# A change to a kernel

A Trainium2 kernel in raw Bass. Each change is traced through the code before it is run; then its result is given, and at the end why.

## The inputs

From the reference program:

~~~python
D_MODEL = 1024
BATCH = 1
SEQ = 512
DEPTH = 1
N_META = 16
ATT_HEADS = 8
ATT_HEAD_DIM = D_MODEL // 16
ATT_WIDTH = ATT_HEADS * ATT_HEAD_DIM
KV_LATENT = D_MODEL // 8
IDX_HEADS = 4
IDX_DIM = D_MODEL // 16
TOPK_MAX = 256
Q_BLOCK = 128
ML_HEADS = 4
ML_V_DIM = D_MODEL // 8
ML_QK_DIM = ML_V_DIM // 2
ML_WIDTH = ML_HEADS * ML_V_DIM
ML_CHUNK = 64
CONV_WIDTH = 4
GATE_SOFTCAP = 15.0
M_INIT = -1e30
D_FF = ((8 * D_MODEL // 3 + 255) // 256) * 256
LN_EPS = 1e-5
IN_SIZES = (ATT_WIDTH, KV_LATENT, IDX_HEADS * IDX_DIM, IDX_DIM, IDX_HEADS,
            2 * ML_HEADS * ML_QK_DIM, ML_WIDTH, ML_WIDTH, ML_HEADS, ML_HEADS)
D_IN = sum(IN_SIZES)
kernel_name = "hymba_dsa_mlstm_macaron_deepnorm"
_drawn_inputs = setup_inputs
def setup_inputs(seed: int = 0) -> dict:
    key = jax.random.key(seed)
    ks = jax.random.split(key, 24)
    beta = (8 * DEPTH) ** -0.25
    f32 = jnp.float32
    def nrm(k, shape, scale):
        return jax.random.normal(k, shape, f32) * scale
    return {
        "x": nrm(ks[0], (BATCH, SEQ, D_MODEL), 1.0),
        "meta_tokens": nrm(ks[1], (N_META, D_MODEL), 1.0),
        "ln1_g": 1.0 + nrm(ks[2], (DEPTH, D_MODEL), 0.02),
        "ln1_b": nrm(ks[3], (DEPTH, D_MODEL), 0.02),
        "ffn1_w_gate": nrm(ks[4], (DEPTH, D_MODEL, D_FF), D_MODEL ** -0.5),
        "ffn1_w_up": nrm(ks[5], (DEPTH, D_MODEL, D_FF), D_MODEL ** -0.5),
        "ffn1_w_down": nrm(ks[6], (DEPTH, D_FF, D_MODEL), D_FF ** -0.5 * beta),
        "w_in": nrm(ks[7], (DEPTH, D_MODEL, D_IN), D_MODEL ** -0.5),
        "w_uk": nrm(ks[8], (DEPTH, ATT_HEADS, ATT_HEAD_DIM, KV_LATENT), ATT_HEAD_DIM ** -0.5),
        "w_uv": nrm(ks[9], (DEPTH, ATT_HEADS, KV_LATENT, ATT_HEAD_DIM), KV_LATENT ** -0.5),
        "kv_norm_g": 1.0 + nrm(ks[10], (DEPTH, KV_LATENT), 0.02),
        "conv_w": nrm(ks[11], (DEPTH, CONV_WIDTH, 2 * ML_HEADS * ML_QK_DIM), CONV_WIDTH ** -0.5),
        "b_igate": nrm(ks[12], (DEPTH, ML_HEADS), 0.1),
        "b_fgate": jnp.linspace(3.0, 6.0, ML_HEADS, dtype=f32)[None, :] + nrm(ks[13], (DEPTH, ML_HEADS), 0.1),
        "ml_norm_g": 1.0 + nrm(ks[14], (DEPTH, ML_WIDTH), 0.02),
        "w_out": nrm(ks[15], (DEPTH, D_MODEL, D_MODEL), D_MODEL ** -0.5 * beta),
        "ln2_g": 1.0 + nrm(ks[16], (DEPTH, D_MODEL), 0.02),
        "ln2_b": nrm(ks[17], (DEPTH, D_MODEL), 0.02),
        "ffn2_w_gate": nrm(ks[18], (DEPTH, D_MODEL, D_FF), D_MODEL ** -0.5),
        "ffn2_w_up": nrm(ks[19], (DEPTH, D_MODEL, D_FF), D_MODEL ** -0.5),
        "ffn2_w_down": nrm(ks[20], (DEPTH, D_FF, D_MODEL), D_FF ** -0.5 * beta),
        "ln3_g": 1.0 + nrm(ks[21], (DEPTH, D_MODEL), 0.02),
        "ln3_b": nrm(ks[22], (DEPTH, D_MODEL), 0.02),
    }
def setup_inputs(seed=0):
    import zlib
    import numpy as np
    out = dict(_drawn_inputs(seed))
    spreads = {}
    factors = {'kv_norm_g': 8.0,
     'b_igate': 64.0,
     'ml_norm_g': 44.838,
     'ln2_g': 2.832,
     'ln2_b': 2.835,
     'ln3_g': 7.568,
     'ln3_b': 7.78}
    for name, (base, spread) in spreads.items():
        noise = np.random.default_rng([zlib.crc32(name.encode()), seed]).standard_normal(out[name].shape)
        drawn = base * np.exp(spread * noise) if base else spread * noise
        out[name] = __import__('jax').numpy.asarray(drawn.astype(out[name].dtype))
    for name, factor in factors.items():
        out[name] = (out[name] * factor).astype(out[name].dtype)
    return out
~~~

## The kernel

This version passes the check below. Parts that the changes do not touch are left out, as marked.

~~~python
from contextlib import ExitStack
import numpy as np
import concourse.bass as bass
from concourse import mybir
F32 = mybir.dt.float32
F32R = mybir.dt.float32r
ALU = mybir.AluOpType
ACT = mybir.ActivationFunctionType
AX = mybir.AxisListType
P = 128
D = 1024
KT = D // P
N_META = 16
SEQ = 512
T = N_META + SEQ
# ... lines 16 to 18 left out
ATT_H, ATT_D, LAT = 8, 64, 128
IDX_H = 4
TOPK = min(256, SEQ // 4)
ML_H, ML_DV = 4, 128
# ... lines 23 to 29 left out
START = [0] + [N_META + P * j for j in range(4)]
ROWS = [N_META] + [P] * 4
NT = len(START)
END = [s + r for s, r in zip(START, ROWS)]
# ... lines 34 to 47 left out
GROUPS = 2 * (NT - 1)
VW = ML_DV + 2
# ... lines 50 to 57 left out
X_LOADS = ((0, 1), (1, 2), (2, 4), (4, 6), (6, 8))
# ... lines 59 to 64 left out
HID0 = {0: 0, 2: FT}
GATE0 = {0: 0, 2: 2}
QUAD0 = {0: 0, 2: 2 * (PAIRS - 1)}
BW = 4 * P
# ... lines 69 to 74 stand in the diff
        def sb(name, shape, dt=F32, scope=ctx):
            return scope.enter_context(nc.sbuf_tensor(name, shape, dt))
        def sem(name):
            return ctx.enter_context(nc.semaphore(name))
        ps = ctx.enter_context(nc.psum_tensor("ps", [P, 8, 512], F32))
# ... lines 80 to 85 left out
        sil = sb("sil", [P, 2, T])
        ht = sb("ht", [P, 2, T])
        ident = sb("ident", [P, P])
# ... lines 89 to 91 left out
        def cols(v, p):
            return halves(v) if p == 0 else v[:, N_META:T]
        def flat(v, p):
            return v if p == 0 else v[:, N_META:T]
        def bank(b, p):
            return pair(b) if p == 0 else ps[:, b, :]
        def moving(v, p):
            if p == 0:
                return [(e, HT, v[:, e * HT:(e + 1) * HT]) for e in range(2)]
            return [(0, SEQ, v[:, N_META:T])]
        def halves(v):
            return v.rearrange("p (b n) -> p b n", b=2)
        def part(v, p, e):
            return v[:, e * HT:(e + 1) * HT] if p == 0 else v[:, N_META + e * HALF_SEQ:N_META + (e + 1) * HALF_SEQ]
        def part_bank(b, p, e):
            return ps[:, b + e, 0:(HT, HALF_SEQ)[p]]
        def parts(v, p):
            return halves(v) if p == 0 else halves(v[:, N_META:T])
        def part_banks(b, p):
            return ps[:, b:b + 2, 0:(HT, HALF_SEQ)[p]]
        split_scope = ExitStack()
        xh = sb("xh", [P, KT, T], F32R, split_scope)
        xl = sb("xl", [P, KT, T], F32R, split_scope)
        with ExitStack() as s:
            hh = sb("hh", [P, FT, T], F32R, s)
            hl = sb("hl", [P, FT, T], F32R, s)
        with ExitStack() as s:
# ... lines 119 to 121 left out
            hraw = sb("hraw", [P, FT, T], F32, s)
        with ExitStack() as s:
            qi = sb("qi", [P, 4, T], F32, s)
# ... lines 125 to 136 stand in the diff
            kvg = sb("kvg", [P, LAT], F32, s)
            bg = sb("bg", [P, 8], F32, s)
            wi = sb("wi", [P, NT, IDX_H], F32, s)
            gates = sb("gates", [P, NT, 36], F32, s)
            parted = sb("parted", [36, 2, T], F32R, s)
            picks = sb("picks", [36, 6 * P], F32R, s)
            tok = sb("tok", [P, NT, 12], F32, s)
            top8 = sb("top8", [P, 2, 8], F32, s)
            keep8 = sb("keep8", [P, 2, 8], F32, s)
            crms = sb("crms", [P, 2, NT], F32, s)
            smax = sb("smax", [P, NT, ATT_H], F32, s)
            nmax = sb("nmax", [P, NT, ATT_H], F32, s)
            rsum = sb("rsum", [P, NT, ATT_H], F32, s)
            rinv = sb("rinv", [P, NT, ATT_H], F32, s)
            bst = sb("bst", [P, ML_H * 4, 6], F32, s)
            mv = sb("mv", [P, ML_H * 4, 2], F32, s)
            mls = sb("mls", [P, 3, ML_H * 4], F32, s)
# ... lines 154 to 158 left out
        def token_block(v, k0, p, e):
            return v[:, k0:k0 + 4, e * HT:(e + 1) * HT] if p == 0 else \
                v[:, k0:k0 + 4, N_META + e * HALF_SEQ:N_META + (e + 1) * HALF_SEQ]
# ... lines 162 to 181 left out
        with ExitStack() as s:
            zrow = sb("zrow", [P, 4, D], F32, s)
            gb = sb("gb", [P, 2, D], F32, s)
        bst3 = sil[:, 0, 0:4 * KT * 6].rearrange("p (j n) -> p j n", j=4)
        mv3 = sil[:, 0, 192:200].rearrange("p (j n) -> p j n", j=4)
        sd3, rstd3 = sil[:, 0, 200:204], sil[:, 0, 204:208]
        SC_OFF = [None] + [sum(END[1:j]) for j in range(1, NT)]
# ... lines 189 to 191 left out
        for G in range(GROUPS):
# ... lines 193 to 197 left out
        st = wt_flat[:, 6 * P + 4 * SEQ:6 * P + 4 * SEQ + 8 * VW].rearrange("p (j c v) -> p j c v", j=4, c=2)
        qi_flat = qi[:, :, :].rearrange("p c t -> p (c t)")
        wts = qi_flat[:, 0:4 * SEQ].rearrange("p (j g q) -> p j g q", j=4, g=ML_H)
        place = (0, 2, 1, 3)
        kw = sil[:, :, :].rearrange("p e t -> p (e t)")[:, 0:1024].rearrange("p (i f) -> p i f", i=4)
        e_arg = sil[0:4, 0, :]
        up = upad[:, :].rearrange("p (c t) -> p c t", c=4)
# ... lines 205 to 211 stand in the diff
        ig_row, lf_row = ht[0:4, 0, :], ht[0:4, 1, :]
        def yml(h):
            return (ht if h < 2 else rows)[:, h % 2, N_META:T]
# ... lines 215 to 217 left out
        cmat = cs[:, :, 0:LAT]
        ki2 = sc[:, 0:NT * P].rearrange("p (j c) -> p j c", j=NT)
# ... lines 220 to 261 left out
        mask_ready = sem("mask_ready")
# ... lines 263 to 268 left out
        ct_turned = sem("ct_turned")
# ... lines 270 to 308 left out
        ql_ready = sem("ql_ready")
        ql_own = sem("ql_own")
        s_done = sem("s_done")
        s_masked = sem("s_masked")
# ... lines 313 to 320 stand in the diff
        y_ready = sem("y_ready")
        yt_turned = sem("yt_turned")
        ya_hi = sem("ya_hi")
        ya_lo = sem("ya_lo")
# ... lines 325 to 362 left out
        def _(sp):
            def load_x(i):
                k0, k1 = X_LOADS[i]
                sp.dma_start(x[:, k0:k1, :], a["x"][:, k0:k1, :]).then_inc(x_in[i], 16)
# ... lines 367 to 388 left out
            def load_gate_up(p, s, f, u):
                slot_free(u, False)
                for m, w in enumerate((a[f"ffn{p // 2 + 1}_w_gate"], a[f"ffn{p // 2 + 1}_w_up"])):
# ... lines 392 to 431 left out
            def load_mixer_params():
# ... lines 433 to 435 left out
                sp.dma_start(kvg[:, :], a["kv_norm_g"].broadcast_to([P, LAT])).then_inc(par_in, 16)
# ... lines 437 to 450 left out
        def _(pool):
            n_pl = [0]
            def link(ins):
                n_pl[0] += 1
                ins.then_inc(pl, 1)
                pool.wait_ge(pl, n_pl[0])
# ... lines 457 to 461 left out
            def x_lo(k, hi_sem, n, done, p):
                pool.wait_ge(hi_sem, n)
                pool.tensor_tensor(flat(xl[:, k, :], p), flat(x[:, k, :], p), flat(xh[:, k, :], p).bitcast(F32), ALU.subtract)\
                    .then_inc(done, 1)
            def sums(p):
# ... lines 467 to 469 left out
                else:
                    pool.wait_ge(nm_spread, ML_H)
                    pool.wait_ge(tok_turned, 1)
                    pool.wait_ge(yml_lo, ML_H)
# ... lines 474 to 477 left out
                def add(m, sq_slot, n):
# ... lines 479 to 481 left out
                    pool.tensor_tensor(ss, ss, flat(sil[:, sq_slot, :], p), ALU.add).then_inc(s["sums_done"], 1)
# ... lines 483 to 495 left out
            def mix_lo(n):
                u = MIX0 + n
                pool.wait_ge(w_hi, u + 1)
                pool.tensor_tensor(wlo[:, u % 2, :], wraw[:, u % 2, :], whi[:, u % 2, :].bitcast(F32), ALU.subtract)\
                    .then_inc(w_lo, 1)
            def mixer():
# ... lines 502 to 515 left out
                pool.memset(v1[:, :, :, ML_DV:VW], 1.0).then_inc(pad_ready, 1)
# ... lines 517 to 524 left out
                for j in range(1, NT):
                    pool.wait_ge(acc_done, 4 * j)
                    d = sc[:, SC_OFF[j] + START[j]:SC_OFF[j] + END[j]]
                    pool.affine_select(out=d, in_=d, compare_op=ALU.is_ge, fill=-MASKED if j == 1 else MASKED, base=0,
                                       pattern=[[-1, P]], channel_multiplier=1).then_inc(idx_masked, 1)
                def causal_mask(j):
                    pool.wait_ge(bias_ready, j)
                    d = sc[:, SC_OFF[j] + START[j]:SC_OFF[j] + END[j]]
                    pool.affine_select(out=d, in_=d, compare_op=ALU.is_ge, fill=UNPICKED, base=0,
                                       pattern=[[-1, P]], channel_multiplier=1).then_inc(mask_ready, 1)
                def decay_mask(h):
                    pool.wait_ge(exp_done, h + 1)
# ... lines 537 to 542 stand in the diff
                    pool.tensor_tensor(parted[32:36, i, N_META:T], row[:, N_META:T], parted[0:4, i, N_META:T].bitcast(F32),
                                       ALU.subtract).then_inc(parted_lo, 1)
                    pool.wait_ge(parted_lo, i + 1)
                pool.wait_ge(w_lo, MIX0 + 5)
# ... lines 547 to 551 left out
                decay_mask(0)
                decay_mask(1)
                causal_mask(2)
                mix_lo(8)
# ... lines 556 to 561 stand in the diff
                    pool.wait_ge(yml_hi, h + 1)
                    pool.tensor_tensor(xl[:, 4 + h, N_META:T], yml(h), xh[:, 4 + h, N_META:T].bitcast(F32),
                                       ALU.subtract)\
                        .then_inc(yml_lo, 1)
                causal_mask(NT - 1)
# ... lines 567 to 572 left out
            for n, q in enumerate(SHARED_ROWS):
# ... lines 574 to 577 left out
        def _(act):
            n_ac = [0]
            def link(ins):
                n_ac[0] += 1
                ins.then_inc(ac, 1)
                act.wait_ge(ac, n_ac[0])
            def hi(u, s, width, late):
                act.wait_ge(raw_in[s], landed(u, s, late))
                act.wait_ge(w_used, u - 1)
                act.activation(whi[:, s, 0:width], wraw[:, s, 0:width], ACT.Copy).then_inc(w_hi, 1)
            def input_hi():
                def x_hi(k):
                    i = [k1 > k for _, k1 in X_LOADS].index(True)
                    act.wait_ge(x_in[i], 16)
                    act.activation(xh[:, k, :], x[:, k, :], ACT.Copy).then_inc(xin_hi, 1)
                def w_first(m):
                    act.wait_ge(first_in[m], 16)
                    act.activation(first_part(whi, m), first_part(wraw, m), ACT.Copy).then_inc(first_hi, 1)
# ... lines 596 to 602 left out
                act.activation(second_parts(whi), second_parts(wraw), ACT.Copy).then_inc(w_hi, 1)
# ... lines 604 to 606 left out
                act.activation(whi[:, 1, 0:HALF_W], wraw[:, 1, 0:HALF_W], ACT.Copy).then_inc(first_hi, 1)
                act.wait_ge(raw_in[1], 32)
                act.activation(whi[:, 1, HALF_W:UW], wraw[:, 1, HALF_W:UW], ACT.Copy).then_inc(w_hi, 1)
            def ffn(p):
                s, u0, late = F[p], UNIT0[p], p > 0
                def hidden(f):
                    act.wait_ge(s["gate_done"], GATE0[p] + f + 1)
                    act.activation(cols(sil[:, f, :], p), bank(4 * f, p), ACT.Silu).then_inc(s["silu_done"], 1)
                def combined_hi(r):
                    act.wait_ge(tsum_ready, 2 * p + r + 1)
                    act.activation(combined(r, p, 0), combined_raw(r, p), ACT.Copy).then_inc(tsum_hi, 1)
                def block_hi(i, g, b):
# ... lines 619 to 624 left out
                    act.activation(block_of(whi, b), block_source(g, b), ACT.Copy).then_inc(*done)
# ... lines 626 to 630 left out
                def snap(i, g, t, e, b):
                    v = (sil, ht)[g]
                    if g == 0:
                        act.wait_ge(s["mul_done"], 2 * i + (HID0[p] + t - 1))
                    act.activation(part(v[:, t, :], p, e), ps[:, 4 * g + b, 0:(HT, HALF_SEQ)[p // 2]], ACT.Copy)\
                        .then_inc(snapped, 1)
                def gate_silu(i, t):
                    act.wait_ge(merged, count4(p, i, 0, 2 + 2 * t))
                    act.activation(flat(sil[:, t, :], p), flat(sil[:, t, :], p), ACT.Silu).then_inc(s["silu_done"], 1)
# ... lines 640 to 723 left out
            def last_rows(t):
                act.wait_ge(z_turned, KT + t)
                act.activation(zrow[:, 2 * t:2 * t + 2, D - P:D], ps[:, 5 + t, 0:HALF_SEQ].rearrange("p (j c) -> p j c", j=2),
                               ACT.Copy).then_inc(z_copied, 1)
                act.wait_ge(var3_done, t + 1)
                act.activation(sd3[:, 2 * t:2 * t + 2], mv3[:, 2 * t:2 * t + 2, 1], ACT.Sqrt).then_inc(sd3_done, 1)
            def copy_rows(m, e):
                act.wait_ge(z_turned, m + 1)
                act.activation(zrow[:, :, bass.ts(m, P)], ps[:, 4 + e, :].rearrange("p (j c) -> p j c", j=4), ACT.Copy)\
                    .then_inc(z_copied, 1)
            def square(p, m, e):
# ... lines 735 to 737 left out
                act.activation(flat(sil[:, e, :], p), flat(x[:, m, :], p), ACT.Square).then_inc(s["sq_done"], 1)
            def norm(p):
                s = F[p]
                for e in range(2):
                    act.wait_ge(s["z_done"], KT + e)
                    act.wait_ge(s["sums_done"], KT)
                    act.activation(part(sil[:, 1, :], p, e), part(x[:, KT - 1, :], p, e), ACT.Square).then_inc(s["sq_done"], 1)
                    act.wait_ge(s["stats_done"], 2 * e + 1)
                    act.activation(part(sil[:, 0, :], p, e), part_bank(4, p, e), ACT.Square).then_inc(s["mu2_done"], 1)
                    act.wait_ge(s["varc_done"], e + 1)
                    act.activation(part(sil[:, 1, :], p, e), part_bank(6, p, e), ACT.Sqrt).then_inc(s["sd_done"], 1)
# ... lines 749 to 766 left out
            def proj_out(n, src, dst, func=ACT.Copy):
                filled(act, n)
                act.activation(dst, src, func).then_inc(proj_evac, 1)
            def mixer():
                for c in range(2):
                    proj_out(c, ps[:, 2 * c, :], qi[:, c, N_META:T])
                hi(MIX0 + 2, 0, UW, False)
                for n, (j0, j1) in ((2, (0, 4)), (3, (4, 5))):
                    filled(act, n)
                    src = ps[:, 4:6, :] if n == 2 else ps[:, 6, 0:256]
                    dst = cs[:, j0:j1, :].rearrange("p j n -> p (j n)")
                    act.activation(halves(dst) if n == 2 else dst, src, ACT.Copy)
                    tiles = src.rearrange("p b (j n) -> p (b j) n", n=256) if n == 2 else src.unsqueeze(1)
                    act.activation(ki2[:, j0:j1, :].rearrange("p j (e c) -> p j e c", e=2),
                                   tiles[:, :, S_KI:S_KI + 64].unsqueeze(2).broadcast_to([P, j1 - j0, 2, 64]), ACT.Copy)\
# ... lines 782 to 786 left out
                act.activation(kit[:, 0:END[3]], ps[:, 4, 0:END[3]], ACT.Copy)
                act.activation(kit[:, END[3]:T], ps[:, 5, 0:P], ACT.Copy).then_inc(ki_ready, 1)
                proj_out(4, ps[:, 0, :], qa[:, 0, N_META:T])
                for k in range(4 * (NT - 1)):
# ... lines 791 to 794 left out
                    src = keys(ROWS[j], END[j], 4 + 2 * (k % 2))
                    dst = like_keys(sil[0:ROWS[j], k % 2, 0:END[j]], END[j])
                    act.activation(dst, src, ACT.Relu).then_inc(relu_done, 1)
                act.wait_ge(gate_in, 1)
                link(act.activation(gate[:, :, :], gate[:, :, :], ACT.Tanh, scale=1.0 / SOFTCAP))
                link(act.activation(gate2[:, :, :], gate[:, :, 4:8], ACT.Exp, scale=-SOFTCAP))
                act.activation(gate2[:, :, :], gate2[:, :, :], ACT.Ln, bias=1.0).then_inc(gate_act, 1)
                proj_out(5, ps[:, 2, :], qa[:, 1, N_META:T])
# ... lines 803 to 808 stand in the diff
                act.activation(parted[:, :, :], wt_flat[0:36, 6 * P:6 * P + 2 * T].rearrange("p (i t) -> p i t", i=2), ACT.Copy)\
                    .then_inc(picks_ready, 1)
                for c in range(2):
                    proj_out(6 + c, ps[:, 2 * c, :], qa[:, 2 + c, N_META:T])
                hi(MIX0 + 5, 1, UW, True)
                for i, row in enumerate((e_arg, lf_row)):
                    act.wait_ge(arg_ready, 1)
                    act.wait_ge(picks_ready, 2)
                    act.activation(parted[0:4, i, N_META:T], row[:, N_META:T], ACT.Copy).then_inc(parted_hi, 1)
# ... lines 818 to 822 left out
                def v_out(n, part):
                    h0 = 2 * (n - 6)
                    if part == 0:
                        proj_out(2 * n, ps[:, 0:2, :].rearrange("p b (j h v) -> p (b j) h v", j=2, h=2),
                                 v1[:, 0:4, h0:h0 + 2, 0:ML_DV])
                    else:
                        proj_out(2 * n + 1, ps[:, 2, 0:256].rearrange("p (h v) -> p h v", h=2),
                                 v1[:, 4, h0:h0 + 2, 0:ML_DV])
                        hi(MIX0 + n + 2, n % 2, UW, True)
                def o_out(use):
                    proj_out(use, ps[:, 2 * (use % 2), :], sg[:, use - 16, N_META:T], ACT.Sigmoid)
                def silu_qk(c):
                    act.wait_ge(conv_done, c + 1)
                    act.activation(qk[:, c, :], qk[:, c, :], ACT.Silu).then_inc(qk_ready, 1)
                def decays(h):
                    act.wait_ge(nm_spread, h + 1)
                    for j in range(1, NT):
# ... lines 840 to 843 left out
                def copy_num(j):
                    for c, b in ((0, 4), (1, 7)):
                        act.wait_ge(num_done, 2 * (j - 1) + c + 1)
                        act.activation(nums[:, c::2, j - 1, :], ps[:, b, 0:2 * VW].rearrange("p (h v) -> p h v", h=2),
                                       ACT.Copy).then_inc(num_copied, 1)
                qk_out(4)
                act.wait_ge(tok_turned, 1)
                tt = ps[:, 6, 0:NT * 96].rearrange("p (j a e) -> p j a e", a=3, e=32)
                act.activation(tok[:, :, 0:4], tt[:, :, 0, 0:4], ACT.Copy, scale=-1.0).then_inc(tok_ready, 1)
# ... lines 853 to 879 left out
                for h in range(QL_DVE, ATT_H):
                    act.wait_ge(ql_done, h + 1)
                    act.activation(ql[:, h, N_META:T], ps[:, 4 + h % 4, :], ACT.Copy).then_inc(ql_ready, 1)
# ... lines 883 to 890 left out
            def mlstm_hi(h):
                act.wait_ge(yml_ready, h + 1)
                act.activation(xh[:, 4 + h, N_META:T], yml(h), ACT.Copy).then_inc(yml_hi, 1)
            def attention():
                def exps(G, qs):
                    j, g = 1 + G // 2, G % 2
                    n = END[j]
                    for q in qs:
                        k = 4 * G + q
                        h = 4 * g + q
                        act.wait_ge(nmax_ready, k + 1)
                        if q == 0 and G >= 2:
                            act.wait_ge(pt_turned, TP0[G - 1])
# ... lines 904 to 918 stand in the diff
                        if G < GROUPS:
# ... lines 920 to 931 stand in the diff
                        act.activation(olt[g], ps[:, 3, :], ACT.Copy).then_inc(ol_ready, 1)
                        if G == 4:
                            hi(MIX0 + 11, 1, UW, True)
# ... lines 935 to 939 left out
                att_hi(NT - 1)
            def att_hi(j):
                act.wait_ge(yt_turned, j)
                act.activation(xh[:, 0:4, START[j]:END[j]], ps[:, 2, :].rearrange("p (c r) -> p c r", c=4),
                               ACT.Copy).then_inc(ya_hi, 1)
# ... lines 945 to 953 left out
            for q in SHARED_ROWS:
                act.wait_ge(centred, q + 1)
                v = half_row(zrow, q)
                act.activation(v, v, ACT.Copy, scale=rstd3[:, q // 2:q // 2 + 1]).then_inc(scaled, 1)
        @block.tensor
        def _(pe):
            def split_product(s, col, k, b, first, last, data, p=0, passes=(0, 1, 2)):
                w_h, w_l = whi[:, s, col:col + P], wlo[:, s, col:col + P]
                a_h, a_l = data
                for n, (w, v) in enumerate(((w_h, a_h), (w_l, a_h), (w_h, a_l))):
# ... lines 964 to 1221 left out
            def mixer():
# ... lines 1223 to 1269 left out
                pe.wait_ge(relu_done, 4 * (NT - 1))
# ... lines 1271 to 1274 left out
                mm.then_inc(ct_turned, 1)
# ... lines 1276 to 1319 left out
                for n in range(N_PROJ, MIX_UNITS):
                    for c in range(2):
# ... lines 1322 to 1326 left out
                        if (n, c) == (N_PROJ, 0):
                            pe.wait_ge(ya_lo, NT - 1)
# ... lines 1329 to 1366 left out
            def state_steps():
                pe.wait_ge(kw_ready, 4)
                pe.wait_ge(proj_evac, 16)
                for i in range(4):
                    for h in range(ML_H):
                        b, o = step_at(i, h // 2)
                        r0 = 64 * (h % 2)
                        mm = pe.matmul(ps[r0:r0 + 64, b, o:o + VW], kw[0:ROWS[i], i, h * 64:(h + 1) * 64],
                                       v1[0:ROWS[i], i, h, :], start=True, stop=True)
                    mm.then_inc(inc_done, 1)
            def scores(j):
# ... lines 1378 to 1381 left out
                for h in range(ML_H):
                    r0 = 64 * (h % 2)
                    mm = pe.matmul(ps[:, 5 + h % 2, (h // 2) * P:(h // 2 + 1) * P], qk[r0:r0 + 64, 2 + h // 2, START[j]:END[j]],
                                   qk[r0:r0 + 64, h // 2, START[j]:END[j]], start=True, stop=True)
                mm.then_inc(s_turned, 1)
            def numerators(j):
# ... lines 1388 to 1391 left out
                for p in range(2):
                    for h in (2 * p, 2 * p + 1):
                        if j > 1 and p == 0:
                            pe.wait_ge(num_copied, 2 * (j - 1) - 1 + h)
                        pe.matmul(ps[:, 4 + 3 * (h % 2), p * VW:(p + 1) * VW], wts[:, j - 1, place[h], :], v1[:, j, h, :],
                                  start=True, stop=False)
                    for h in (2 * p, 2 * p + 1):
                        r0 = 64 * (h % 2)
                        mm = pe.matmul(ps[:, 4 + 3 * (h % 2), p * VW:(p + 1) * VW], qs[r0:r0 + 64, p, (j - 1) * P:j * P],
# ... lines 1401 to 1408 left out
            def lat_queries():
                pe.wait_ge(wt_ready, 4)
                pe.wait_ge(par_in, 16 * 5)
                for h in range(ATT_H):
# ... lines 1413 to 1417 left out
                    pe.matmul(ps[:, 4 + h % 4, :], wuk[r0:r0 + 64, h // 2, :], qa[r0:r0 + 64, h // 2, N_META:T],
                              start=True, stop=True).then_inc(ql_done, 1)
            def turn_mlstm(heads):
                for h in heads:
# ... lines 1422 to 1426 left out
                    for j in range(4):
                        mm = pe.transpose(turned_head(h)[:, j * P:(j + 1) * P], nums[:, h, j, 0:ML_DV], ident[:, :])
                    mm.then_inc(hn_turned, 1)
            def attention():
                def scores(k):
                    j, h = 1 + k // ATT_H, k % ATT_H
                    n = END[j]
# ... lines 1434 to 1437 left out
                    if k == ATT_H * (NT - 2):
                        pe.wait_ge(yml_ready, ML_H)
                    parts = 1 if n <= 512 else 2
                    w = n // parts
                    for e in range(parts):
                        mm = pe.matmul(ps[:, 4 + 2 * (k % 2) + e, 0:w], ql[:, h, START[j]:END[j]],
                                       ct[:, e * w:(e + 1) * w], start=True, stop=True)
                    mm.then_inc(s_done, 1)
                def turn(G, i):
                    t = TP0[G] + i
                    if i == 0:
                        pe.wait_ge(p_ready, 4 * G + 4)
# ... lines 1450 to 1467 stand in the diff
                        pe.wait_ge(ya_lo, j - 1)
                    for h in range(ATT_H):
                        mm = pe.matmul(ps[:, 2, h * ATT_D:(h + 1) * ATT_D], olt[h // 4][:, (h % 4) * P:(h % 4 + 1) * P],
                                       wuv[:, h, :], start=True, stop=True)
                    mm.then_inc(y_done, 1)
                def turn_y(j):
                    pe.wait_ge(y_ready, j)
                    for c in range(4):
                        mm = pe.transpose(ps[:, 2, c * P:(c + 1) * P], yatt[:, c * P:(c + 1) * P], ident[:, :])
                    mm.then_inc(yt_turned, 1)
                late = None
                for G in range(GROUPS + 1):
                    last_tile = 1 + (G - 1) // 2
# ... lines 1481 to 1492 left out
                    if G >= 1:
                        for i in range(last_tile + 1):
                            if 2 <= i + 1 <= last_tile:
# ... lines 1496 to 1501 left out
                        late = last_tile if (G - 1) % 2 else None
                pe.wait_ge(yml_lo, ML_H)
                pe.wait_ge(s_masked, ATT_H * (NT - 1))
# ... lines 1505 to 1517 left out
        def _(dve):
            n_dv = [0]
            def link(ins):
                n_dv[0] += 1
                ins.then_inc(dv, 1)
                dve.wait_ge(dv, n_dv[0])
            def lo(u, s, width):
                dve.wait_ge(w_hi, u + 1)
                dve.tensor_tensor(wlo[:, s, 0:width], wraw[:, s, 0:width], whi[:, s, 0:width].bitcast(F32), ALU.subtract)\
                    .then_inc(w_lo, 1)
            def second_gate_up_lo(m):
                c = slice(m * HALF_W, (m + 1) * HALF_W)
                dve.wait_ge(w_hi, UNIT0[2] + 2)
                dve.tensor_tensor(wlo[:, 1, c], wraw[:, 1, c], whi[:, 1, c].bitcast(F32), ALU.subtract)\
                    .then_inc(w_lo if m else first_lo, 1)
            def inputs():
                def first_low(m):
                    dve.wait_ge(first_hi, m + 1)
                    dve.tensor_tensor(first_part(wlo, m), first_part(wraw, m), first_part(whi, m).bitcast(F32), ALU.subtract)\
                        .then_inc(first_lo, 1)
                def x_low(k):
                    dve.wait_ge(xin_hi, k + 1)
                    dve.tensor_tensor(xl[:, k, :], x[:, k, :], xh[:, k, :].bitcast(F32), ALU.subtract).then_inc(x_split, 1)
# ... lines 1541 to 1567 left out
            def ffn(p):
# ... lines 1569 to 1574 left out
                def combine_tokens():
                    def made(r, x0, x1):
                        dve.tensor_tensor(combined_raw(r, p), x0, x1, ALU.subtract).then_inc(tsum_ready, 1)
# ... lines 1578 to 1601 left out
                def combine_weights(i, g, n):
# ... lines 1603 to 1608 left out
                    dve.tensor_tensor(wsum(n), x0, x1, ALU.subtract if n else ALU.add).then_inc(wsum_ready, 1)
# ... lines 1610 to 1721 left out
            def norm_rows():
# ... lines 1723 to 1731 left out
                def variance(t):
# ... lines 1733 to 1736 left out
                    for j in (2 * t, 2 * t + 1):
                        ins = dve.bn_aggr(mv3[:, j, :], bst3[:, j, :])
# ... lines 1739 to 1744 left out
                def centre(q):
                    v = half_row(zrow, q)
                    dve.scalar_tensor_tensor(v, v, mv3[:, q // 2, 0:1], gain(q), ALU.subtract, ALU.mult).then_inc(centred, 1)
# ... lines 1748 to 1776 left out
            def norm(p):
# ... lines 1778 to 1788 left out
                def variance(e):
# ... lines 1790 to 1792 left out
                    dve.tensor_tensor(var, var, part(sil[:, 0, :], p, e), ALU.subtract).then_inc(s["var_done"], 1)
                    dve.wait_ge(s["var_done"], e + 1)
                    dve.tensor_scalar(var, var, eps, eps, ALU.add, ALU.max).then_inc(s["varc_done"], 1)
                def inverse(e):
                    dve.wait_ge(s["sd_done"], e + 1)
                    dve.reciprocal(part_bank(6, p, e), part(sil[:, 1, :], p, e)).then_inc(s["rstd_done"], 1)
                def centre(z, mean):
                    dve.tensor_tensor(z, z, mean, ALU.subtract).then_inc(s["sub_done"], 1)
# ... lines 1801 to 1807 left out
                def half_scales(e):
                    dve.wait_ge(s["rstd_done"], e + 1)
                    for k in range(early):
                        ins = scale(part(x[:, k, :], p, e), part_bank(6, p, e))
                        if e == 1:
                            ins.then_inc(s["norm_done"], 1)
# ... lines 1814 to 1840 left out
                for q in range(KT - OWN_LO, KT):
                    b = vec[:, V_B[p] + q:V_B[p] + q + 1]
                    dve.wait_ge(s["hi_done"], q + 1)
                    dve.scalar_tensor_tensor(flat(xl[:, q, :], p), flat(x[:, q, :], p), b,
                                             flat(xh[:, q, :], p).bitcast(F32), ALU.add, ALU.subtract)                        .then_inc(s["own_done"], 1)
            def index_scores():
# ... lines 1847 to 1854 left out
                dve.tensor_scalar(crms[:, 0, :], crms[:, 0, :], 1.0 / LAT, EPS, ALU.mult, ALU.add).then_inc(c_ms, 1)
# ... lines 1856 to 1861 left out
                dve.tensor_tensor(cmat, cmat, kvg[:, :].unsqueeze(1).broadcast_to([P, NT, LAT]), ALU.mult).then_inc(c_ready, 1)
# ... lines 1863 to 1891 left out
            def gate_rows():
# ... lines 1893 to 1905 left out
                for j in range(1, NT):
                    ins = dve.tensor_scalar(e_arg[:, START[j]:END[j]], lf_row[:, START[j]:END[j]],
                                            m_row[:, START[j] - 1:START[j]], None, ALU.add)
                ins.then_inc(arg_ready, 1)
# ... lines 1910 to 1912 left out
                dve.scalar_tensor_tensor(em_out, b_row, -1.0, m_row, ALU.mult, ALU.subtract).then_inc(row_ready, 1)
            def convolve(tiles):
                for c in tiles:
                    dve.wait_ge(proj_evac, 8 + c + 1)
                    for t in range(CONV):
                        tap = vec[:, V_CONV + 4 * t + c:V_CONV + 4 * t + c + 1]
                        src = up[:, c, t:t + T]
                        if t == 0:
                            ins = dve.tensor_scalar(qk[:, c, :], src, tap, None, ALU.mult)
                        else:
                            ins = dve.scalar_tensor_tensor(qk[:, c, :], src, tap, qk[:, c, :], ALU.mult, ALU.add)
                        if t < CONV - 1:
                            link(ins)
                    ins.then_inc(conv_done, 1)
            def decayed_queries():
                dve.wait_ge(esp_ready, 2)
                for c in range(2):
                    dve.wait_ge(qk_ready, c + 1)
                    dve.tensor_tensor(qs[:, c, :], qk[:, c, N_META:T], esp[:, c, :], ALU.mult).then_inc(qs_ready, 1)
            def decayed_keys():
                for i in range(4):
                    R = ROWS[i]
# ... lines 1935 to 1940 left out
            def states():
# ... lines 1942 to 1944 left out
                for j in range(1, 4):
                    for c in range(2):
                        b, o = (4 + 3 * c, j * VW) if j < 3 else (3, c * VW)
                        e = END[j] - 1 - N_META
                        ins = dve.scalar_tensor_tensor(st[:, j, c, :], st[:, j - 1, c, :], esp[:, c, e:e + 1],
# ... lines 1950 to 1952 left out
                ins.then_inc(st_ready, 1)
            def mlstm():
                def weights(j):
                    dve.wait_ge(s_turned, j)
                    if j == 1:
                        dve.wait_ge(wt_masked, ML_H)
# ... lines 1959 to 1964 left out
            def mlstm_norm():
                for j in range(4):
                    dve.wait_ge(num_copied, 2 * (j + 1))
                    for h in range(ML_H):
# ... lines 1969 to 1971 left out
                for q in range(ML_H * 4):
# ... lines 1973 to 1975 left out
                hj = lambda v: v.rearrange("p (h j) -> p h j", h=ML_H)
                em = tok[:, :, :].rearrange("p j e -> p e j")[:, 4:8, 1:NT]
# ... lines 1978 to 1984 left out
                for h in range(QL_DVE):
                    dve.wait_ge(ql_done, h + 1)
                    dve.tensor_copy(ql[:, h, N_META:T], ps[:, 4 + h % 4, :]).then_inc(ql_own, 1)
# ... lines 1988 to 1990 left out
            def normed_mlstm(heads):
                for h in heads:
                    for j in range(4):
                        q = h * 4 + j
                        v = nums[:, h, j, 0:ML_DV]
                        ins = dve.tensor_scalar(v, v, mv[:, q, 0:1], mls[:, 2, q:q + 1], ALU.subtract, ALU.mult)
                    ins.then_inc(hn_ready, 1)
            def gated_mlstm(heads):
                for h in heads:
                    dve.wait_ge(hn_turned, h + 1)
                    g = vec[:, V_MLG + h:V_MLG + h + 1]
                    dve.scalar_tensor_tensor(yml(h), turned_head(h), g, sg[:, h, N_META:T], ALU.mult, ALU.mult)\
                        .then_inc(yml_ready, 1)
            def attention():
                def masked(k):
                    j, h = 1 + k // ATT_H, k % ATT_H
                    n = END[j]
# ... lines 2008 to 2012 left out
                    dst, msk = (like_keys(v, n) for v in (sbuf[k % 4][:, 0:n], sc[:, SC_OFF[j]:SC_OFF[j] + n]))
# ... lines 2014 to 2027 left out
                def att_lo(j):
                    dve.wait_ge(ya_hi, j)
                    dve.tensor_tensor(xl[:, 0:4, START[j]:END[j]], ps[:, 2, :].rearrange("p (c r) -> p c r", c=4),
# ... lines 2031 to 2044 stand in the diff
                        select(4, r, r + 1)
                for G in range(GROUPS + 1):
                    last_tile = 1 + (G - 1) // 2
                    for half in range(2):
                        if G < GROUPS:
                            for q in (2 * half, 2 * half + 1):
                                masked(4 * G + q)
                        if half == 0:
# ... lines 2053 to 2066 stand in the diff
                    late_round(G, 1)
                normalise(late)
                att_lo(late)
            inputs()
# ... lines 2071 to 2097 left out
_COLUMNS = {0: [(C_QI, 256)], 1: [(C_CKV, LAT), (C_KI, S_IF - LAT), (C_IF, 8)], 2: [(C_QA, 256)], 3: [(C_QA + 256, 256)],
# ... lines 2099 to 2129 left out
~~~

## The check

Each version is built for the chip and then run in the instruction-level simulator with its race detector on. The run must end, and the outputs must be finite and agree with the reference within bounds. A version can fail by a data race, a semaphore race, a deadlock, NaN or inf, wrong values, a read of memory that it has not written, or a refusal by the build. The simulator fills memory that was never written with NaN and refuses most reads of bytes that still belong to an earlier tile.

## Change 1, to the kernel above

~~~diff
--- before.py
+++ after.py
@@ -69,6 +69,7 @@
 MASKED, TAKEN, UNPICKED = -2.0e38, -3.0e38, -1.0e30
 ABSENT = 3.2e38
 DROPS = END[1] - TOPK
+META_ROWS = 32
 def build(nc, a, out):
     ctx = ExitStack()
     with ctx:
@@ -125,12 +126,18 @@
             qa = sb("qa", [P, 4, T], F32, s)
             ql = sb("ql", [P, ATT_H, T], F32, s)
             ct = sb("ct", [P, T], F32, s)
-            cs = sb("cs", [P, NT, 256], F32, s)
+            with ExitStack() as c_scope:
+                cs = sb("cs", [P, NT, 256], F32, c_scope)
+            c_parts = sb("c_parts", [P, NT, 256], F32R, s)
+            clo, chi = c_parts[:, :, 0:LAT], c_parts[:, :, LAT:2 * LAT]
             wuk = sb("wuk", [P, 4, LAT], F32, s)
             wuv = sb("wuv", [P, ATT_H, ATT_D], F32, s)
             qk = sb("qk", [P, 4, T], F32, s)
             upad = sb("upad", [P, 4 * (T + CONV - 1)], F32, s)
-            v1 = sb("v1", [P, NT, ML_H, VW], F32, s)
+            with ExitStack() as v_scope:
+                v1 = sb("v1", [P, NT, ML_H, VW], F32, v_scope)
+            pts = sb("pts", [P, NT * ML_H * VW], F32R, s)
+            meta_c = sb("meta_c", [64, LAT], F32R, s)
             sg = sb("sg", [P, 4, T], F32, s)
             sc = sb("sc", [P, sum(END[1:])], F32, s)
             rows = sb("rows", [P, 2, T], F32, s)
@@ -205,7 +212,9 @@
         nums = upad[:, 0:ML_H * 4 * VW].rearrange("p (h j v) -> p h j v", h=ML_H, j=4)
         pbuf = [qi[:, :, :], qa[:, :, :]]
         pt_flat = v1[:, :, :, :].rearrange("p j h v -> p (j h v)")
-        sbuf = [sil[:, 0, :], sil[:, 1, :], pt_flat[:, 1024:1024 + T], pt_flat[:, 1024 + T:1024 + 2 * T]]
+        sbuf = [sil[:, 0, :], sil[:, 1, :], pt_flat[:, 2048:2048 + T], qk[:, 3, :]]
+        pt_h = [pts[:, e * 512:(e + 1) * 512] for e in range(2)]
+        pt_l = [pts[:, (2 + e) * 512:(3 + e) * 512] for e in range(2)]
         qk_flat = qk[:, :, :].rearrange("p c t -> p (c t)")
         olt = [qk_flat[:, g * 512:(g + 1) * 512] for g in range(2)]
         yatt = qk_flat[:, 1024:1536]
@@ -313,8 +322,10 @@
         nmax_ready = sem("nmax_ready")
         p_ready = sem("p_ready")
         pt_turned = sem("pt_turned")
-        pt_even = sem("pt_even")
-        pt_odd = sem("pt_odd")
+        pt_hi = sem("pt_hi")
+        pt_lo = sem("pt_lo")
+        c_hi = sem("c_hi")
+        c_lo = sem("c_lo")
         pv_step = sem("pv_step")
         ol_ready = sem("ol_ready")
         y_done = sem("y_done")
@@ -537,6 +548,16 @@
                     d = wts[:, :, place[h], :]
                     pool.affine_select(out=d, in_=d, compare_op=ALU.is_ge, fill=0.0, base=0,
                                        pattern=[[0, 4], [1, P]], channel_multiplier=-1).then_inc(wt_masked, 1)
+                def split_latents():
+                    pool.wait_ge(c_hi, 1)
+                    pool.wait_ge(ct_turned, 1)
+                    pool.tensor_tensor(clo, cmat, chi.bitcast(F32), ALU.subtract).then_inc(c_lo, 1)
+                    m = N_META
+                    link(pool.memset(meta_c[:, :].bitcast(F32), 0.0))
+                    for e, r in enumerate((0, 32)):
+                        pool.wait_ge(c_lo, e + 1)
+                        pool.tensor_copy(meta_c[r:r + m, :], chi[0:m, 0, :].bitcast(F32)).then_inc(c_lo, 1)
+                    pool.wait_ge(c_lo, 3)
                 pool.wait_ge(idx_masked, NT - 1)
                 for i, row in enumerate((e_arg, lf_row)):
                     pool.wait_ge(parted_hi, i + 1)
@@ -556,6 +577,7 @@
                 decay_mask(2)
                 decay_mask(3)
                 mix_lo(9)
+                split_latents()
                 causal_mask(3)
                 mix_lo(N_PROJ)
                 for h in range(ML_H):
@@ -803,6 +825,7 @@
                 act.wait_ge(ct_turned, 1)
                 act.activation(ct[:, 0:END[3]], ps[:, 4, 0:END[3]], ACT.Copy)
                 act.activation(ct[:, END[3]:T], ps[:, 5, 0:P], ACT.Copy).then_inc(ct_ready, 1)
+                act.activation(chi[:, :, :], cmat, ACT.Copy).then_inc(c_hi, 1)
                 hi(MIX0 + 4, 0, UW, False)
                 act.wait_ge(pad_ready, 3)
                 act.activation(picks[:, :], wt_flat[0:36, 0:6 * P], ACT.Copy).then_inc(picks_ready, 1)
@@ -904,15 +927,14 @@
                         act.activation(pbuf[G % 2][:, q, 0:n], sbuf[k % 4][:, 0:n], ACT.Exp,
                                        bias=nmax[:, j, h:h + 1], scale=ATT_SCALE,
                                        accum_out=rsum[:, j, h:h + 1]).then_inc(p_ready, 1)
-                def copy_odd(G, tiles):
+                def weights_hi(G, tiles):
                     for i in tiles:
                         t = TP0[G] + i
-                        if t % 2 == 1:
-                            act.wait_ge(pt_turned, t + 1)
-                            if t >= 2:
-                                act.wait_ge(pv_step, t - 1)
-                            act.activation(pt_flat[0:ROWS[i], 512:1024], ps[0:ROWS[i], 1, :], ACT.Copy)\
-                                .then_inc(pt_odd, 1)
+                        R = META_ROWS if i == 0 else P
+                        act.wait_ge(pt_turned, t + 1)
+                        if t >= 2:
+                            act.wait_ge(pv_step, t - 1)
+                        act.activation(pt_h[t % 2][0:R, :], ps[0:R, t % 2, :], ACT.Copy).then_inc(pt_hi, 1)
                 late = None
                 for G in range(GROUPS + 1):
                     for half in range(2):
@@ -920,12 +942,12 @@
                             exps(G, (2 * half, 2 * half + 1))
                         if half == 0:
                             if G >= 1:
-                                copy_odd(G - 1, (0, 1))
+                                weights_hi(G - 1, (0, 1))
                         if (G, half) in HEAD_HI:
                             mlstm_hi(HEAD_HI.index((G, half)))
                     if G >= 1:
                         j, g = 1 + (G - 1) // 2, (G - 1) % 2
-                        copy_odd(G - 1, range(2, j + 1))
+                        weights_hi(G - 1, range(2, j + 1))
                         act.wait_ge(pv_step, TP0[G])
                         if G - 1 >= 2:
                             act.wait_ge(y_done, j - 1)
@@ -1450,18 +1472,28 @@
                     if t == 0:
                         pe.wait_ge(proj_evac, 2 * N_PROJ)
                     if t >= 2:
-                        pe.wait_ge(pt_even if t % 2 == 0 else pt_odd, t // 2)
+                        pe.wait_ge(pt_lo, t - 1)
                     for q in range(4):
-                        mm = pe.transpose(ps[0:ROWS[i], t % 2, q * P:(q + 1) * P], pbuf[G % 2][:, q, START[i]:END[i]],
-                                          ident[:, :])
+                        k0, k1 = (START[i], END[i]) if i else (0, META_ROWS)
+                        mm = pe.transpose(ps[0:k1 - k0, t % 2, q * P:(q + 1) * P], pbuf[G % 2][:, q, k0:k1], ident[:, :])
                     mm.then_inc(pt_turned, 1)
                 def weigh(G, i):
                     t = TP0[G] + i
-                    pe.wait_ge(pt_even if t % 2 == 0 else pt_odd, t // 2 + 1)
-                    if i == 0 and G >= 1:
-                        pe.wait_ge(ol_ready, G)
-                    pe.matmul(ps[:, 3, :], cmat[0:ROWS[i], i, :], pt_flat[0:ROWS[i], (t % 2) * 512:(t % 2 + 1) * 512],
-                              start=(i == 0), stop=(i == 1 + G // 2)).then_inc(pv_step, 1)
+                    if i == 0:
+                        pe.wait_ge(pt_hi, t + 1)
+                        if G >= 1:
+                            pe.wait_ge(ol_ready, G)
+                        pe.wait_ge(c_lo, 3)
+                        m = N_META
+                        pe.matmul(ps[:, 3, :], clo[0:m, 0, :], pt_h[t % 2][0:m, :], start=True, stop=False)
+                        pe.wait_ge(pt_lo, t + 1)
+                        pe.matmul(ps[:, 3, :], meta_c[:, :], pt_h[t % 2][0:64, :], start=False, stop=False).then_inc(pv_step, 1)
+                        return
+                    pe.wait_ge(pt_hi, t + 1)
+                    pe.matmul(ps[:, 3, :], chi[:, i, :], pt_h[t % 2], start=False, stop=False)
+                    pe.matmul(ps[:, 3, :], clo[:, i, :], pt_h[t % 2], start=False, stop=False)
+                    pe.wait_ge(pt_lo, t + 1)
+                    pe.matmul(ps[:, 3, :], chi[:, i, :], pt_l[t % 2], start=False, stop=(i == 1 + G // 2)).then_inc(pv_step, 1)
                 def project(j):
                     pe.wait_ge(ol_ready, 2 * j)
                     if j >= 2:
@@ -2031,14 +2063,16 @@
                                       xh[:, 0:4, START[j]:END[j]].bitcast(F32), ALU.subtract).then_inc(ya_lo, 1)
                 normed_mlstm((0, 1))
                 late = None
-                def copy_even(G, tiles):
+                def weights_lo(G, tiles):
                     for i in tiles:
                         t = TP0[G] + i
-                        if t % 2 == 0:
-                            dve.wait_ge(pt_turned, t + 1)
-                            if t >= 2:
-                                dve.wait_ge(pv_step, t - 1)
-                            dve.tensor_copy(pt_flat[0:ROWS[i], 0:512], ps[0:ROWS[i], 0, :]).then_inc(pt_even, 1)
+                        dve.wait_ge(pt_hi, t + 1)
+                        if i == 0:
+                            ins = dve.tensor_tensor(pt_h[t % 2][32:32 + META_ROWS, :], ps[0:META_ROWS, t % 2, :],
+                                                    pt_h[t % 2][0:META_ROWS, :].bitcast(F32), ALU.subtract)
+                        else:
+                            ins = dve.tensor_tensor(pt_l[t % 2], ps[:, t % 2, :], pt_h[t % 2].bitcast(F32), ALU.subtract)
+                        ins.then_inc(pt_lo, 1)
                 def late_round(G, place):
                     if (G, place) in LATE_AT:
                         r = LATE_ROUND + LATE_AT.index((G, place))
@@ -2053,14 +2087,14 @@
                             if late is not None:
                                 normalise(late)
                             if G >= 1:
-                                copy_even(G - 1, (0, 1))
+                                weights_lo(G - 1, (0, 1))
                             late_round(G, 0)
                         if (G, half) in ((0, 1), (2, 0)):
                             normed_mlstm((2 + G // 2,))
                         if (G, half) in HEAD_GATED:
                             gated_mlstm((HEAD_GATED.index((G, half)),))
                     if G >= 1:
-                        copy_even(G - 1, range(2, last_tile + 1))
+                        weights_lo(G - 1, range(2, last_tile + 1))
                         if late is not None:
                             att_lo(late)
                         late = last_tile if (G - 1) % 2 else None
~~~

### Trace

1. Hunks in order.
- `META_ROWS = 32`.
- `cs` is scoped and freed, and `c_parts` (F32R, same size) follows it with views `clo` (columns 0:128) and `chi` (128:256). `v1` is scoped and freed, `pts` (F32R, 5·4·130 = 2600 columns) follows it, and `meta_c` [64,128] F32R is new.
- `sbuf[2]` moves to `pt_flat[:, 2048:2576]` and `sbuf[3]` to `qk[:, 3, :]`. `pt_h` is `pts` 0:1024 and `pt_l` is `pts` 1024:2048.
- `pt_even`/`pt_odd` become `pt_hi`, `pt_lo`, `c_hi`, `c_lo`.
- Pool gains `split_latents`, called after `mix_lo(9)`.
- ACT writes `chi` from `cmat`.
- ACT `weights_hi` copies PSUM bank t%2 for every tile.
- PE `turn` waits on `pt_lo` and transposes 32 keys for i=0. `weigh` becomes split products into bank 3.
- DVE `weights_lo` forms the low parts.

2. Space and aliasing. `c_parts` has the size of `cs` and `pts` the size of `v1`, each allocated right after the other is freed, so each is laid over it. Growth is `meta_c`, 512 bytes per partition. `clo` then covers `cmat = cs[:, :, 0:LAT]`, and `chi` covers `cs` columns 128:256, which hold the ki, wi and gate columns (`_COLUMNS` entry 1).

3. ACT write of `chi`. Is `cmat` final? ACT has passed `act.wait_ge(ct_turned, 1)`, and PE raises that after transposing `cmat`. The PE wait on `c_ready` lies in left-out lines. Are columns 128:256 of `cs` still read? `ki2` is copied from PSUM, not from `cs`. The gate input is consumed before `act.wait_ge(gate_in, 1)`, which precedes the new line. PE waits `relu_done` at 16 before `ct_turned`. The DVE readers of `wi` and the gate columns are left out, so this stays open on unseen lines.

4. `split_latents`, first line: `pool.tensor_tensor(clo, cmat, chi.bitcast(F32), ALU.subtract)`. It waits `c_hi` 1 and `ct_turned` 1, so `chi` is written and the PE read of `cmat` is done before `clo` overwrites it. After the change `weigh` no longer reads `cmat`. One doubt remains. `chi` was written under the name `c_parts`, and `cmat` is read afterwards under the name `cs`. The bytes are disjoint (0:128 against 128:256 of each tile row), so no byte read has changed owner.

5. `c_lo` counts. The subtract gives 1. The copy for e=0 waits 1 and gives 2, and the copy for e=1 waits 2 and gives 3. Each increment follows a wait on the one before. PE waits 3. The memset is linked before both copies. The copy to `meta_c[32:48]` reads partitions 0:16 and writes 32:48 on GpSimd. The Trainium skill, GPSIMD Engine Reference, states that core k owns partitions 16k to 16k+15 for ordinary compute. The passing code has Pool write `parted[32:36]` from rows on partitions 0:4, a shift of the same kind, which lowers the doubt without closing it. The memset writes `meta_c` through an F32 view, and a float32r matmul then reads it. The Trainium skill does not say whether the build objects.

6. Counts for `pt_hi` and `pt_lo`. With t = TP0[G]+i, each tile increments each once.
- t=0: turn has no wait on `pt_lo`. ACT waits `pt_turned` 1, DVE waits `pt_hi` 1, and weigh waits `pt_hi` 1 and `pt_lo` 1.
- t=2: turn waits `pt_lo` 1, so DVE has finished bank 0 of t=0, and ACT finished before it. ACT waits `pv_step` 1 before rewriting `pt_h[0]`.
- A middle or last t follows the same offsets.

DVE's write of `pt_l[t%2]` is ordered after weigh t−2 through `pt_hi` t+1, which ACT raises after `pv_step` t−1. ACT and DVE read bank t%2 one after the other, so there is no collision. `pv_step` still rises once per tile, on the last matmul. The Trainium skill, TensorE page, states that matmuls end in program order, so the earlier ones in the tile are covered.

7. Deadlock. ACT tile t needs `pv_step` t−1, which needs `pt_lo` t−1, which needs `pt_hi` t−1. DVE now depends on ACT for every tile. In group G, DVE runs masked(4G, 4G+1), weights_lo(0,1), masked(4G+2, 4G+3), then the rest. ACT runs exps, weights_hi(0,1), exps, then the rest, in the same sequence. The PE order sits in left-out lines. The printed orders show no cycle.

8. Meta tile values. Keys 0:32 are transposed, and n = END[j] ≥ 144, so all were written by Exp. `pt_h` rows 0:32 hold the high part and rows 32:64 the low part. `meta_c` holds `chi` at rows 0:16 and 32:48 with zeros elsewhere. The product is chi·hi + chi·lo, and `clo[0:16]`·hi is added with `start=True`. Keys 16:32 meet zeros and are finite. Rows 0:64 of `pt_h[t%2]` are all written for this t before `pt_lo` t+1. All matmuls start at row 0 and write bank 3 as one group, which is correct.

9. The i=0 DVE line has one PSUM input, one SBUF input at partition 0, and its output at partition 32 over 32 partitions. The DVE reads rows 0:32 and writes rows 32:64 while PE reads rows 0:16, and the written rows are disjoint from both reads. The operands are legal as far as the printed rules go.

10. `sbuf[3] = qk[:, 3, :]` is `qk_flat` 1584:2112, clear of `olt` (0:1024) and `yatt` (1024:1536). Its first write is `masked(3)` on DVE. Among the earlier readers of `qk[:, 3]` is PE `scores(j)` (`2 + h // 2`). DVE `weights(j)` waits `s_turned` j up to 4 before attention, which closes the PE read. The earlier ACT Silu write is ordered through PE's wait in left-out lines.

11. `pts` over `v1`. The last readers of `v1` are PE `numerators`. ACT waits `num_done` in `copy_num` before attention, so its `pt_h` writes follow. DVE waits `num_copied` 8 in `mlstm_norm`. `sbuf[2]` at 2048:2576 fits within 2600, is written and read under the name `v1`, and lies past `pt_l`.

12. Unwritten rows. The new ACT copy reads all 128 partitions of `cmat` tile 0, where ROWS is 16. ACT fills `cs[:, 0:4]` from full PSUM banks 4:6, and DVE already multiplies the whole `cmat` by `kvg`. Those rows are therefore written under the name `cs`. Whether rows 16:128 are finite depends on the left-out projection. PE reads only rows 0:16 of tile 0.

13. Weighing. The printed waits close every new ordering. The open items are the unseen readers of `cs` columns 128:256, and the build's treatment of the F32-view memset feeding a float32r matmul. Neither is shown as a fault by a printed line. The riskiest new access is ACT's write of `chi` over live `cs` bytes, placed after `act.wait_ge(ct_turned, 1)` and `gate_in`. The forecast is a pass, with a build refusal or a race as the remaining risks.

Verdict before the run: it passes the check (chance of passing: 57 in 100).

### Result

The version passed the check. It also gave the right result on a Trainium2 chip.

## Why change 1 passed

A near version failed with a data race:

~~~text
RaceCondition: Serialization hazard (Pool instruction with Q7 core 0 writing SBUF partitions 32-47 then Pool instruction with Q7 core 2 writing SBUF partitions 32-47): the earlier instruction is Pool instruction #68 and engine Pool is only synchronized with Pool instructions through #66 when the current instruction issues; two Q7 cores both reading, or both writing, the same 16 SBUF partitions at the same time can corrupt data and hang the Pool engine (seen on trn2 hardware). Make the Pool engine wait for the earlier instruction's completion before it issues the current one.
Earlier instruction:
[cut]
~~~

From that version to this one:

~~~diff
--- before.py
+++ after.py
@@ -555,6 +555,8 @@
                     m = N_META
                     link(pool.memset(meta_c[:, :].bitcast(F32), 0.0))
-                    for r in (0, 32):
+                    for e, r in enumerate((0, 32)):
+                        pool.wait_ge(c_lo, e + 1)
                         pool.tensor_copy(meta_c[r:r + m, :], chi[0:m, 0, :].bitcast(F32)).then_inc(c_lo, 1)
+                    pool.wait_ge(c_lo, 3)
                 pool.wait_ge(idx_masked, NT - 1)
                 for i, row in enumerate((e_arg, lf_row)):
~~~

The weakest place was `split_latents` on the Pool queue. The copy to `meta_c[32:48]` reads `chi[0:m, 0, :]` on partitions 0:16 and writes partitions 32:48, both by Q7 core 0. The message states the rule: two Q7 cores writing the same 16 partitions at once is a hazard unless Pool waits for the earlier instruction. The Trainium skill, GPSIMD Engine Reference, agrees that consecutive Pool instructions are no barrier between cores. On trn2 this has been seen to corrupt data and hang the engine, as the message says; the near version was not run on a chip.

In the near version nothing on Pool waited for the copies. The message (earlier #68, synchronized through #66) likely pairs the second copy, #68 after the linked memset #66, with the next full-width Pool instruction, likely the `affine_select` of `causal_mask(3)`, where core 2 writes 32:48. `pool.wait_ge(c_lo, 3)` at the end of `split_latents` closes that: the subtract gives 1, the copies give 2 and 3. `pool.wait_ge(c_lo, e + 1)` also serializes the copies; whether it is needed alone is not run. The older shifted write to `parted[32:36]` is followed by `pool.wait_ge(parted_lo, i + 1)`.

The trace in hindsight. The trace missed the closing line. Step 5 counted `c_lo` to 3 and flagged the shifted copy, but for the count of 3 credited only PE's wait, never `pool.wait_ge(c_lo, 3)` on Pool. Step 13 named the `chi` write as riskiest instead. Step 9's "the written rows are disjoint from both reads" holds, with rows 32:64 against 0:32 and 0:16. Step 5's fixed map of core k to partitions 16k to 16k+15 is false as a general rule: the cores are counted from the operand's start partition, and that map is only the case of start 0. Steps 3, 7, 10 and 12 rested on left-out lines, and step 2 assumed the overlay. The simulator and chip runs settle the readers of `cs` 128:256, the F32-view memset and the shifted copy's legality.

To carry over. When a change adds a GpSimd instruction that writes partitions other than those it reads, look at the next Pool instruction as well as the previous one, and find a Pool wait on the shifted instruction's completion before another core writes those 16 partitions.
